# A change to a kernel

A Trainium2 kernel in raw Bass. Each change is traced through the code before it is run; then its result is given, and at the end why.

## The inputs

From the reference program:

~~~python
D_MODEL = 1024
BATCH = 1
SEQ = 256
DEPTH = 2
CHUNK = 64
Q_BLOCK = 128
HEAD_DIM = 64
HEADS_FOX = 6
HEADS_SB = 5
HEADS_DSA = 5
IDX_HEADS = 8
IDX_DIM = 64
DSA_TOPK_MAX = 256
D_FF = 4 * D_MODEL
PLE_DIM = 256
ROPE_THETA = 10000.0
LN_EPS = 1e-5
N_BRANCH = 3
NEG = -1e30
DEEPNORM_ALPHA = (2 * DEPTH) ** 0.25
DEEPNORM_BETA = (8 * DEPTH) ** -0.25
W_FOX = HEADS_FOX * HEAD_DIM
W_SB = HEADS_SB * HEAD_DIM
W_DSA = HEADS_DSA * HEAD_DIM
IN_SPLITS = (W_FOX, W_FOX, W_FOX, HEADS_FOX,
             W_SB, W_SB, W_SB,
             W_DSA, HEAD_DIM, HEAD_DIM,
             IDX_HEADS * IDX_DIM, IDX_DIM, IDX_HEADS,
             N_BRANCH * D_MODEL)
C_IN = sum(IN_SPLITS)
GRID_W = 64
CTX_LEN = 256
N_MIXERS = 4
N_MOD = 9
D_FF_2 = 2816
EPS = 1e-6
ROPE_BASE = 10000.0
ROPE_DIM = 64
NEG_INF = -1e30
MLA_HEADS = 8
MLA_Q_RANK = 512
MLA_KV_RANK = 256
MLA_NOPE = 128
MLA_ROPE = ROPE_DIM
MLA_V = 128
SWA_Q_HEADS = 16
SWA_KV_HEADS = 4
SWA_GROUP = SWA_Q_HEADS // SWA_KV_HEADS
def setup_inputs(seed=0):
    out = dict(first_inputs(seed))
    for name, value in second_inputs(seed + 1).items():
        if name != "x":
            out[name + "_2"] = value
    return out
def setup_inputs(seed=0):
    import zlib
    import numpy as np
    out = dict(_drawn_inputs(seed))
    spreads = {}
    factors = {'b_forget': 2.977,
     'mod_b_2': 2.841,
     'norm_g_2': 8.0,
     'final_norm_g_2': 2.775,
     'mla_q_norm_2': 8.0,
     'mla_kv_norm_2': 8.0,
     'swa_sink_2': 8.0}
    for name, (base, spread) in spreads.items():
        noise = np.random.default_rng([zlib.crc32(name.encode()), seed]).standard_normal(out[name].shape)
        drawn = base * np.exp(spread * noise) if base else spread * noise
        out[name] = jnp.asarray(drawn.astype(out[name].dtype))
    for name, factor in factors.items():
        out[name] = (out[name] * factor).astype(out[name].dtype)
    return out
~~~

## The kernel

This version passes the check below. Parts that the changes do not touch are left out, as marked.

~~~python
from contextlib import ExitStack
import concourse.bass as bass
import concourse.mybir as mybir
import numpy as np
F32 = mybir.dt.float32
F32R = mybir.dt.float32r
ALU = mybir.AluOpType
ACT = mybir.ActivationFunctionType
AX = mybir.AxisListType
EXP_LN_SET = 6
P = 128
D = 1024
KT = D // P
S = 256
LAYERS = 2
DH = 64
HALF = 64
W_FOX, W_SB, W_DSA = 6 * DH, 5 * DH, 5 * DH
IDX_HEADS = 8
# ... lines 20 to 33 left out
TOPK = min(256, S // 4)
# ... lines 35 to 48 left out
SLOTS = 3
CHUNK = 2048
# ... lines 51 to 65 left out
FF_COL, IW_COL = 64, 70
QK_ORDER = [0, 6, 5, 7, 8, 9, 1, 2, 3, 4]
# ... lines 68 to 79 left out
MOD_GROUP = 6
# ... lines 81 to 88 left out
def attention_script():
    n = len(HEADS)
    out = [("decay", a) for a in range(2)]
    index, rounds = iter(range(IDX_HEADS)), iter(range(TOPK // 8))
# ... lines 93 to 138 left out
    out, after = [], FFN_MOD_AFTER[FFN_MODS[unit][0]]
# ... lines 140 to 145 left out
HALVES = [slice(0, S), slice(S, 2 * S)]
# ... lines 147 to 154 left out
def swa_end(unit):
    t, half = swa_place(unit[0])
# ... lines 157 to 188 left out
class Counts:
# ... lines 190 to 197 left out
    def next(self, sem, k=1):
        self.seen[sem] = self.seen.get(sem, 0) + k
        return self.value(sem, self.seen[sem])
    def did(self, sem, k=1):
        self.made[sem] = self.made.get(sem, 0) + k
        self.last = sem
        return k
    def own(self):
        return self.value(self.last, self.made[self.last])
    def credit(self, sem, k=1):
        self.eng.sem_inc(sem, k)
        self.made[sem] = self.made.get(sem, 0) + k
    def passes(self, name, times, *rings):
        before = dict(self.seen), dict(self.made), [r.used for r in rings]
# ... lines 212 to 250 left out
def constants():
# ... lines 252 to 294 left out
    _a = 0
    for _name, _n in _group.items():
        CONST_AT[_name] = (_a, _n)
        _a += _n
# ... lines 299 to 305 stand in the diff
            'abs_ready': 5,
            'arg_ready': 5,
            'bf_in': 16,
            'c_in': 16,
            'centred': 16,
            'chunk_used': 72,
            'd_free': 56,
# ... lines 313 to 325 left out
            'lo_made': 72,
# ... lines 327 to 337 left out
            'p_room': 1,
# ... lines 339 to 341 left out
            's_free': 26,
# ... lines 343 to 358 left out
def build(nc, dram, out, per_pass, measured):
    ctx = ExitStack()
    with ctx:
        def sem(name):
            return ctx.enter_context(nc.semaphore(name))
# ... lines 364 to 370 left out
        raw = [fixed(f"raw{s}", [P, CHUNK]) for s in range(SLOTS)]
        w_hi = [fixed(f"w_hi{s}", [P, CHUNK], F32R) for s in range(SLOTS)]
        w_lo = [fixed(f"w_lo{s}", [P, CHUNK], F32R) for s in range(SLOTS)]
        xs = fixed("xs", [P, KT, 2 * S])
        cst = fixed("cst", [P, N_FIXED])
        phase = fixed("phase", [P, N_PHASE])
# ... lines 377 to 416 left out
        x_hi = at("x_hi", 0, [P, KT, S], F32R)
# ... lines 418 to 439 left out
        rows_a = at("rows_a", 32, [P, P])
        rows_m = at("rows_m", 33, [P, LAYERS, P])
        rows_d = at("rows_d", 35, [P, P])
        x_tok = at("x_tok", 40, [P, 2, D])
# ... lines 444 to 448 left out
        for (l, which), (h_off, un_off) in UNIT_OFFSETS.items():
# ... lines 450 to 481 left out
        neg_tri, neg_ones, row_mask, sb_mask, idx_mask = (
            const(phase, n) for n in ("neg_tri", "neg_ones", "row_mask", "sb_mask", "idx_mask"))
        cos_a, sin_a, cos_b, sin_b = (const(phase, n) for n in ("cos_a", "sin_a", "cos_b", "sin_b"))
        cos_2, sin_2, win_mask, sel, fold_2 = (const(phase, n) for n in ("cos_2", "sin_2", "win_mask", "sel", "fold_2"))
# ... lines 486 to 488 left out
        landed = [sem(f"landed{s}") for s in range(SLOTS)]
        hi_made, lo_made, chunk_used = sem("hi_made"), sem("lo_made"), sem("chunk_used")
        raw_set = sem("raw_set")
        consts_in, rows_in, x_in, c_in, bf_in, p_in, phase_in = (
            sem(n) for n in ("consts_in", "rows_in", "x_in", "c_in", "bf_in", "p_in", "phase_in"))
        d_full, d_free = sem("d_full"), sem("d_free")
        a_full, a_free = sem("a_full"), sem("a_free")
        s_full, s_free = sem("s_full"), sem("s_free")
        t_full, t_free = sem("t_full"), sem("t_free")
        v_full, v_free = sem("v_full"), sem("v_free")
        apart = sem("apart")
        v_step, a_step = sem("v_step"), sem("a_step")
        x_ready, x_hi_made, x_lo_made = sem("x_ready"), sem("x_hi_made"), sem("x_lo_made")
        inputs_ready, sum_ready, scaled = sem("inputs_ready"), sem("sum_ready"), sem("scaled")
        x_tile, tile_squared, acc_ready = sem("x_tile"), sem("tile_squared"), sem("acc_ready")
        cond_exp, cond_ready, cond_made = (sem(n) for n in ("cond_exp", "cond_ready", "cond_made"))
        mod_in, mod_full = sem("mod_in"), sem("mod_full")
        mod_summed, sums_used, rows_copied, cols_full = sem("mod_summed"), sem("sums_used"), sem("rows_copied"), sem("cols_full")
        p_room, p_copied, p_hi_made, p_lo_made = (sem(n) for n in ("p_room", "p_copied", "p_hi_made", "p_lo_made"))
# ... lines 508 to 520 left out
        u_ready, h_hi_made, h_lo_made = sem("u_ready"), sem("h_hi_made"), sem("h_lo_made")
        unit_ready, unit_hi_made, unit_lo_made = sem("unit_ready"), sem("unit_hi_made"), sem("unit_lo_made")
        c_tile, q_ready = sem("c_tile"), sem("q_ready")
        turn_full = sem("turn_full")
# ... lines 525 to 530 stand in the diff
            c = Counts(sp, per_pass, measured)
            n = [0]
            def slot_free():
                kind, k = RING_ORDER[n[0] - SLOTS] if n[0] >= SLOTS else ("main", n[0] - SLOTS)
                if kind == "main":
                    sp.wait_ge(lo_made, c.value(lo_made, k + 1 + SLOTS))
                else:
                    sp.wait_ge(mod_summed, k + 1)
            def chunk(pieces):
                s = n[0] % SLOTS
                slot_free()
                for k, (dst, src) in enumerate(pieces(raw[s])):
                    last = k == len(pieces(raw[s])) - 1
                    sp.dma_start(dst, src).then_inc(landed[s], c.did(landed[s], LANDED - 16 * k if last else 16))
                n[0] += 1
            def view(slot, kt, width):
                return slot[:, 0:kt * width].rearrange("p (k n) -> p k n", k=kt)
# ... lines 548 to 570 stand in the diff
                def qkv(pieces):
                    return lambda slot: [(view(slot, KT, 256)[:, :, a:a + w],
                                          w_in[:, b:b + w].rearrange("(k p) n -> p k n", p=P)) for a, b, w in pieces]
                def up(b, half):
                    src, cols = ups[b], slice(512 * half, 512 * half + 512)
                    if b == 0:
                        return whole(src[:, cols], 3, 512)
                    return lambda slot: [
                        (view(slot, 3, 512)[:, 0:2, :], src[0:256, cols].rearrange("(k p) n -> p k n", p=P)),
                        (view(slot, 3, 512)[HALF * (b - 1):HALF * b, 2, :], src[256:320, cols]),
                        (view(slot, 3, 512)[HALF * (2 - b):HALF * (3 - b), 2, :], dram["constants"][0:HALF, N_FIXED + N_PHASE + N_PHASE2:])]
                def modulation(j):
                    sp.wait_ge(mod_full, c.value(mod_full, j + 1))
                    layer, step, first = MOD_GROUPS1[j // MOD_GROUP]
                    cols = bass.ds(i * (256 * step) + 256 * (first + j % MOD_GROUP), 256)
                    sp.dma_start(mod_slot, dram["mod_w_2"][layer][:, cols].rearrange("(k p) n -> p k n", p=P)
                                 ).then_inc(mod_in, c.did(mod_in, 16))
                for k, (kind, what) in enumerate(MAIN):
# ... lines 589 to 593 left out
                    if k == 62:
                        sp.dma_start(c_tok[:, :, :], dram["ctx_2"][0].rearrange("(t p) d -> p t d", p=P)).then_inc(c_in, c.did(c_in, 16))
                    if k == 6:
                        sp.wait_ge(p_room, c.next(p_room))
                        sp.dma_start(p_tok[:, :, :], dram["p"][i, 0].rearrange("(t p) d -> p t d", p=P)).then_inc(p_in, c.did(p_in, 16))
                        sp.dma_start(bf[FF_COL:FF_COL + 6, :], dram["b_forget"][i].rearrange("(a b) -> a b", b=1)).then_inc(bf_in, c.did(bf_in, 16))
                    if kind in ("qk", "v"):
                        chunk(qkv(QKV_PIECES[what + 10 if kind == "v" else QK_ORDER[what]]))
                    elif kind == "gate":
                        chunk(qkv([(0, GATE + D * what[0] + 256 * what[1], 256)]))
                    elif kind == "up":
                        chunk(up(*what))
                    elif kind == "out":
                        chunk(whole(dram["w_out"][i][:, 256 * what:256 * what + 256], KT, 256))
                    elif kind == "plegate":
                        chunk(whole(dram["w_ple_gate"][i][:, 256 * what:256 * what + 256], KT, 256))
                    elif kind == "ple":
                        chunk(whole(dram["w_ple"][i], 2, D))
# ... lines 612 to 617 left out
            sp.wait_ge(m_lo_made, 4 * LAYERS)
            sp.dma_start(phase[:, 0:N_PHASE2], dram["constants"][:, N_FIXED + N_PHASE:N_FIXED + N_PHASE + N_PHASE2]).then_inc(phase_in, 16)
            sp.dma_start(sink[:, :], dram["swa_sink_2"][0:1, :].to_broadcast([P, SWA_H])).then_inc(phase_in, 16)
# ... lines 621 to 625 left out
            def unit_ffn(l, which):
                w_in, w_out = dram["ffn_w_in_2"][l, which], dram["ffn_w_out_2"][l, which]
                count, layer, first = FFN_MODS[l, which]
                for j in range(2):
                    for kind, k in ffn_stream((l, which)):
                        if kind == "mod":
                            cols = bass.ds(j * (256 * count) + 256 * (first + k - k % 2), 512)
# ... lines 633 to 677 left out
            for t in range(2):
                sp.wait_ge(y_copied, 2 * t + 2)
                sp.dma_start(out[P * t:P * t + P, :], y_tok[:, t, :]).then_inc(stored, 16)
            sp.wait_ge(stored, 32)
        @block.scalar
        def _(act):
            c = Counts(act, per_pass, measured)
            n = [0]
            def prep(upto):
                while n[0] <= min(upto, len(WIDTHS) - 1):
                    s, at = n[0] % SLOTS, RING_PLACE["main", n[0]]
                    act.wait_ge(landed[at % SLOTS], c.value(landed[at % SLOTS], LANDED * (at // SLOTS + 1)))
                    act.wait_ge(chunk_used, c.value(chunk_used, n[0] + 1))
                    middle = WIDTHS[n[0]] // 2
                    for w in (slice(0, middle), slice(middle, 2 * middle)):
                        act.copy(w_hi[s][:, w], raw[at % SLOTS][:, w]).then_inc(hi_made, c.did(hi_made))
                    n[0] += 1
            def do(func, o, i, bias=0.0, scale=1.0, **kw):
                return act.activation(o, i, func, bias=bias, scale=scale, **kw)
            def split_hi(dst, src, ready, made):
                act.wait_ge(ready, c.next(ready))
                act.wait_ge(c.last, c.own())
                do(ACT.Copy, dst, src).then_inc(made, c.did(made))
            def rstd(v, r):
                act.wait_ge(variance_ready, c.next(variance_ready))
                act.wait_ge(c.last, c.own())
                do(ACT.Ln, r, v).then_inc(a_step, c.did(a_step))
                act.wait_ge(c.last, c.own())
                do(ACT.Exp, r, r, scale=-0.5).then_inc(rstd_made, c.did(rstd_made))
            def layer_norm(g, bias):
                for k in range(KT):
                    act.wait_ge(centred, c.next(centred))
                    do(ACT.Square, sq1[:, k, :], xs[:, k, 0:S]).then_inc(squared, c.did(squared))
                rstd(t1[:, 0, 0:S], t1[:, 1, 0:S])
                for k in range(KT + 2):
                    if k < KT:
                        act.wait_ge(scaled, c.next(scaled))
                        do(ACT.Identity, x_hi[:, k, :], xs[:, k, 0:S], bias=ln_cols[:, bias, k:k + 1]).then_inc(x_hi_made, c.did(x_hi_made))
                    if k >= 2:
                        t = k - 2
                        act.wait_ge(x_lo_made, c.next(x_lo_made))
                        do(ACT.Identity, xs[:, t, 0:S], xs[:, t, 0:S], bias=ln_cols[:, bias, t:t + 1]).then_inc(x_ready, c.did(x_ready))
            a_at = [0]
            used = [0]
            def passed():
                prep(used[0] + 2)
                used[0] += 1
# ... lines 725 to 737 stand in the diff
            def sigmoid(o):
                act.wait_ge(c.last, c.own())
                do(ACT.Exp, o, bank[6 + a_at[0] % 2][:, :].rearrange("p (t s) -> p t s", t=2), scale=-1.0).then_inc(a_free, c.did(a_free))
                act.wait_ge(c.last, c.own())
                do(ACT.Ln, o, o, bias=one).then_inc(a_step, c.did(a_step))
                act.wait_ge(c.last, c.own())
                do(ACT.Exp, o, o, scale=-1.0).then_inc(gate_made, c.did(gate_made))
            c.seen[x_lo_made] = KT
            for i in c.passes("layers", LAYERS):
                a_at[0] = 0
                m = 0
                def forget_logs():
                    act.wait_ge(ff_abs, c.next(ff_abs))
                    fr = slice(FF_COL, FF_COL + 6)
                    act.wait_ge(c.last, c.own())
                    do(ACT.Exp, logit[1][fr, 0:S], logit[0][fr, 0:S], scale=-1.0).then_inc(a_step, c.did(a_step))
                    act.wait_ge(c.last, c.own())
                    do(ACT.Ln, logit[1][fr, 0:S], logit[1][fr, 0:S], bias=one[fr, :]).then_inc(ff_log, c.did(ff_log))
# ... lines 756 to 764 left out
                for what, a in SCRIPT:
                    if what in ("score", "turn"):
                        kind, h = HEADS[a]
                    if what == "out":
                        act.wait_ge(v_full, c.next(v_full, 2))
                        for rows, x, t in out_places(a):
                            do(ACT.Copy, o_hi[rows, x, t, :], bank[3][rows, 0:S]).then_inc(o_hi_made, c.did(o_hi_made))
                    elif what == "score" and kind != "sb":
# ... lines 773 to 775 left out
                        do(ACT.Exp, L[:, 0:128], L[:, 0:128], bias=st[:, 2:3], scale=SCALE, accum_out=st[:, 4:5]).then_inc(exp_made, c.did(exp_made))
                        do(ACT.Exp, L[:, 128:384], L[:, 128:384], bias=st[:, 3:4], scale=SCALE,
                           accum_out=st[:, 5:6]).then_inc(exp_made, c.did(exp_made))
                    elif what == "score":
                        act.wait_ge(abs_ready, c.next(abs_ready))
                        act.wait_ge(c.last, c.own())
                        do(ACT.Exp, soft[a % 3], soft[a % 3], scale=-1.0).then_inc(a_step, c.did(a_step))
                        act.wait_ge(c.last, c.own())
                        do(ACT.Ln, soft[a % 3], soft[a % 3], bias=one).then_inc(log_made, c.did(log_made))
                    elif what == "turn" and kind == "sb":
                        act.wait_ge(arg_ready, c.next(arg_ready))
                        act.wait_ge(c.last, c.own())
                        do(ACT.Exp, turned_w[a % 2], turned_w[a % 2]).then_inc(stick_ready, c.did(stick_ready))
                    elif what == "index":
# ... lines 790 to 792 left out
                        do(ACT.Relu, soft[a % 2], bank[6 + a_at[0] % 2][:, 0:384]).then_inc(a_free, c.did(a_free))
# ... lines 794 to 826 left out
                for k in range(16):
# ... lines 828 to 833 left out
                    do(ACT.Relu, t1[:, k % 2, :], bank[6 + a_at[0] % 2][:, :]).then_inc(a_free, c.did(a_free))
# ... lines 835 to 848 left out
            def square_tile(t, width):
                act.wait_ge(x_tile, c.next(x_tile))
                do(ACT.Square, acc[:, 0, 0:width] if t == 0 else sqt[:, t % 2, 0:width], xs[:, t, 0:width]).then_inc(tile_squared, c.did(tile_squared))
# ... lines 852 to 906 left out
            def soft_attention(units, scale, hi, ends, with_sink):
                for s in range(len(units) + 4):
# ... lines 909 to 915 left out
                    if s < len(units):
                        act.wait_ge(logits_ready, c.next(logits_ready))
                        st, L, b = stat[s % 3], prob[s % 3], score_banks[s % 4]
                        h, part = units[s]
                        if part < 2:
# ... lines 921 to 923 left out
                            if with_sink:
                                act.wait_ge(c.last, c.own())
                                do(ACT.Exp, st[:, 5:6], sink[:, h:h + 1], bias=st[:, 2:3]).then_inc(exp_made, c.did(exp_made))
# ... lines 927 to 932 left out
            def rank_hi(ks):
                for k in ks:
                    act.wait_ge(u_ready, c.next(u_ready))
                    dst = cq_hi[:, k, :] if k < 4 else ckv_hi[:, k - 4, :]
                    do(ACT.Copy, dst, cqkv[:, k, :]).then_inc(h_hi_made, c.did(h_hi_made))
            def mla():
                c.seen[a_full] += 2
                a_at[0] += 2
                for k in range(6):
# ... lines 942 to 944 left out
                    do(ACT.Square, acc[:, k // 4, :] if k in (0, 4) else sqt[:, k % 2, :], cqkv[:, k, :]).then_inc(tile_squared, c.did(tile_squared))
# ... lines 946 to 975 left out
            def first_squares(s, ts):
                for t in ts:
                    dst = sq_all[:, t, HALVES[s]] if t else acc[:, 0, HALVES[s]]
                    do(ACT.Square, dst, xs[:, t, HALVES[s]]).then_inc(tile_squared, c.did(tile_squared))
# ... lines 980 to 995 left out
        def _(dve):
            c = Counts(dve, per_pass, measured)
            n, used = [0], [0]
            def prep(upto):
                while n[0] <= min(upto, len(WIDTHS) - 1):
                    s, r = n[0] % SLOTS, RING_PLACE["main", n[0]] % SLOTS
                    middle = WIDTHS[n[0]] // 2
                    for half, w in enumerate((slice(0, middle), slice(middle, 2 * middle))):
                        dve.wait_ge(hi_made, c.value(hi_made, 2 * n[0] + half + 1))
                        signal = lo_made if half else v_step
                        dve.tensor_tensor(w_lo[s][:, w], raw[r][:, w], w_hi[s][:, w].bitcast(F32), ALU.subtract).then_inc(signal, c.did(signal))
                    n[0] += 1
            def passed():
                prep(used[0] + 2)
# ... lines 1010 to 1026 left out
            def bump(sem):
                dve.wait_ge(c.last, c.own())
                dve.sem_inc(sem, 1)
                c.made[sem] = c.made.get(sem, 0) + 1
# ... lines 1031 to 1037 left out
                a_at[0] += 1
                return bank[6 + (a_at[0] - 1) % 2]
            def s_bank():
                s_at[0] += 1
# ... lines 1042 to 1065 stand in the diff
            dve.wait_ge(c.last, c.own())
            copy(cols_a[:, :], b[:, 0:120]).then_inc(v_step, c.did(v_step))
            copy(cols_mod[:, :, :], b[:, 120:264].rearrange("p (l t) -> p l t", l=2)).then_inc(v_step, c.did(v_step))
            copy(cols_d[:, :], b[:, 264:286]).then_inc(d_free, c.did(d_free))
            dve.wait_ge(c.last, c.own())
            copy(cond[:, :, :], cols_d[:, 6:22].rearrange("p (c k) -> p c k", c=2)).then_inc(cond_ready, c.did(cond_ready))
            prep(1)
            e = t3[:, 0, 0:16].rearrange("p (c k) -> p c k", c=2)
            dve.wait_ge(cond_exp, c.next(cond_exp))
            dve.wait_ge(c.last, c.own())
            ts(e, e, 1.0, None, ALU.add).then_inc(v_step, c.did(v_step))
            dve.wait_ge(c.last, c.own())
# ... lines 1078 to 1084 stand in the diff
                bump(variance_ready)
            def refine(v, r, w):
                dve.wait_ge(rstd_made, c.next(rstd_made))
                dve.wait_ge(c.last, c.own())
# ... lines 1089 to 1093 left out
            def add_up(t):
# ... lines 1095 to 1097 left out
                tt(x_sum, xs[:, 0, 0:S] if t == 1 else x_sum, xs[:, t, 0:S], ALU.add).then_inc(v_step, c.did(v_step))
            def layer_norm(g, bias, meanwhile=None):
                bump(sum_ready)
                dve.wait_ge(s_full, c.next(s_full))
                b = s_bank()
                for k in range(KT):
                    if k == 0:
                        dve.wait_ge(c.last, c.own())
                    stt(xs[:, k, 0:S], b[:, 0:S], -1.0 / D, xs[:, k, 0:S], ALU.mult, ALU.add).then_inc(centred, c.did(centred))
                bump(s_free)
# ... lines 1108 to 1111 left out
                variance(t1[:, 0, 0:S], b, D, LN_EPS)
# ... lines 1113 to 1116 left out
                for k in range(KT + 1):
                    if k < KT:
                        stt(xs[:, k, 0:S], xs[:, k, 0:S], ln_cols[:, g, k:k + 1], t1[:, 1, 0:S], ALU.mult, ALU.mult).then_inc(scaled, c.did(scaled))
                    if k:
                        dve.wait_ge(x_hi_made, c.next(x_hi_made))
                        stt(x_lo[:, k - 1, :], xs[:, k - 1, 0:S], ln_cols[:, bias, k - 1:k], x_hi[:, k - 1, :].bitcast(F32),
                            ALU.add, ALU.subtract).then_inc(x_lo_made, c.did(x_lo_made))
            c.seen[mod_full] = 1
            def mod_row(q):
                dve.wait_ge(mod_full, c.next(mod_full))
                b = d_bank()
                if q % MOD_GROUP:
                    dve.wait_ge(c.last, c.own())
                    tt(mod_rows[:, :], b[:, 0:256], mod_rows[:, :], ALU.add).then_inc(d_free, c.did(d_free))
                else:
                    copy(mod_rows[:, :], b[:, 0:256]).then_inc(d_free, c.did(d_free))
# ... lines 1133 to 1139 left out
            def mod_sum(q):
# ... lines 1141 to 1143 left out
                dve.wait_ge(landed[at % SLOTS], LANDED * (at // SLOTS + 1))
# ... lines 1145 to 1159 left out
            for i in c.passes("layers", LAYERS):
# ... lines 1161 to 1164 left out
                def mod(m):
                    if m in MOD_TURN:
                        layer, step, first = MOD_GROUPS1[MOD_TURN.index(m)]
                        dve.wait_ge(d_full, c.next(d_full))
                        add_columns(layer, i, step, first, d_bank()).then_inc(d_free, c.did(d_free))
                    if m in MOD_AFTER:
                        mod_row(MOD_AFTER.index(m))
                def up_done(w):
                    b, half = w
                    dve.wait_ge(gate_made, c.next(gate_made, 2))
                    for q in range(2):
                        t = 4 * half + 2 * q
# ... lines 1177 to 1179 left out
                        tt(g, pair(d_bank()[:, :]), g, ALU.mult).then_inc(d_free, c.did(d_free))
# ... lines 1181 to 1188 left out
                fr = slice(FF_COL, FF_COL + 6)
                z, w, cum = qk[fr, T_SK4, :], logit[1][fr, 0:S], chosen[fr, 0:S]
                def forget(k):
# ... lines 1192 to 1203 left out
                    elif k == 4:
# ... lines 1205 to 1208 left out
                        copy(iwt[:, :, :], b[:, 16:16 + 2 * BOTH].rearrange("p (t c) -> p t c", t=2)[:, :, IW_COL - FF_COL:]).then_inc(s_free, c.did(s_free))
                def turned_tiles(k):
                    t, cnt, nth = ROTATED[k]
                    turn = t2[:, nth % 2, 0:cnt * S].rearrange("p (t s) -> p t s", t=cnt)
# ... lines 1213 to 1218 stand in the diff
                        tt(turn[:, j, :], b[:, S * j:S * j + S], sn, ALU.mult).then_inc(signal, c.did(signal))
                    for j in range(cnt):
                        tt(qk[:, t + j, :], qk[:, t + j, :], cs, ALU.mult).then_inc(v_step, c.did(v_step))
                    dve.wait_ge(c.last, c.own())
                    tt(qk[:, t:t + cnt, :], qk[:, t:t + cnt, :], turn, ALU.add).then_inc(roped, c.did(roped))
                def projected(k):
                    t = 2 * QK_ORDER[k]
# ... lines 1226 to 1228 left out
                    copy(qk[:, t:t + 2, :], pair(d_bank()[:, :])).then_inc(d_free, c.did(d_free))
# ... lines 1230 to 1233 left out
                for k in range(5):
                    projected(k)
                    if k == 0:
                        for part in (o_hi, o_lo):
                            dve.memset(part[HALF:P, 1, 2, :].bitcast(F32), 0.0).then_inc(v_step, c.did(v_step))
# ... lines 1239 to 1241 left out
                copy(t3[:, 0, :], bank[2][:, :]).then_inc(t_free, c.did(t_free))
                bump(p_room)
                bump(p_copied)
# ... lines 1245 to 1248 left out
                def values(k):
                    dve.wait_ge(c.last, c.own())
                    dve.wait_ge(d_full, c.next(d_full))
                    copy(v_tok[:, :, 256 * k:256 * k + 256], pair(d_bank()[:, :])).then_inc(d_free, c.did(d_free))
# ... lines 1253 to 1256 left out
                queries = ((0, slice(0, 128)), (1, slice(128, 384)))
                for what, a in SCRIPT:
                    if what in ("score", "norm", "turn"):
                        kind, h = HEADS[a]
                    if what == "out":
                        dve.wait_ge(v_full, c.next(v_full, 2))
                        places = out_places(a)
                        for k, (rows, x, t) in enumerate(places):
                            dve.wait_ge(o_hi_made, c.next(o_hi_made))
                            signal = v_step if k < len(places) - 1 else v_free
                            tt(o_lo[rows, x, t, :], bank[3][rows, 0:S], o_hi[rows, x, t, :].bitcast(F32), ALU.subtract).then_inc(signal, c.did(signal))
                    elif what == "decay":
# ... lines 1269 to 1272 left out
                        stt(decay[:, a % 2, 128:384], b[:, 0:256], -1.0 / SCALE, row_mask, ALU.mult, ALU.add).then_inc(d_free, c.did(d_free))
                    elif what == "score" and kind != "sb":
                        dve.wait_ge(s_full, c.next(s_full))
                        b, L, st = s_bank(), logit[a % 3], stat[a % 3]
                        if kind == "fox":
                            dve.wait_ge(c.last, c.own())
                            stt(L[:, 0:128], b[:, 0:128], cq8[:, 0, h:h + 1], decay[:, a % 2, 0:128], ALU.add, ALU.add).then_inc(v_step, c.did(v_step))
                            stt(L[:, 128:384], b[:, 128:384], cq8[:, 1, h:h + 1], decay[:, a % 2, 128:384], ALU.add, ALU.add).then_inc(s_free, c.did(s_free))
                        else:
                            dve.wait_ge(c.last, c.own())
                            tt(L, b[:, 0:384], chosen[:, :], ALU.add).then_inc(s_free, c.did(s_free))
# ... lines 1284 to 1288 left out
                    elif what == "score":
# ... lines 1290 to 1293 left out
                        stt(z[:, 256:384], b[:, 256:384], SCALE, sb_mask[:, 0:128], ALU.mult, ALU.add).then_inc(s_free, c.did(s_free))
# ... lines 1295 to 1308 left out
                    elif what == "turn":
                        dve.wait_ge(t_full, c.next(t_full))
                        if kind != "sb":
                            dve.wait_ge(c.last, c.own())
                            copy(turned_w[a % 2], bank[2][:, 0:384]).then_inc(t_free, c.did(t_free))
                        else:
                            dve.wait_ge(c.last, c.own())
                            tt(turned_w[a % 2], bank[2][:, 0:384], logit[a % 3], ALU.add).then_inc(t_free, c.did(t_free))
# ... lines 1317 to 1326 left out
                    elif what == "topk":
                        settle_apart()
                        for q, cols in queries:
                            dve.max(top8[:, q, :], score[:, cols]).then_inc(v_step, c.did(v_step))
# ... lines 1331 to 1442 left out
            def h_steps(l, j, s, steps):
                cols = HALVES[s]
# ... lines 1445 to 1469 left out
            def residual_half(t, s, b, sem):
                cols = HALVES[s]
# ... lines 1472 to 1575 left out
            def soft_attention(units, scale, hi, lo_part, ends, with_sink, meanwhile=None):
                for s in range(len(units) + 4):
                    if s < len(units):
                        h, part = units[s]
# ... lines 1580 to 1700 left out
            def swa():
# ... lines 1702 to 1727 left out
                def values(s):
                    if s in (0, 2):
                        dve.wait_ge(d_full, c.next(d_full))
                        copy(vw[:, s:s + 2, :], pair(d_bank()[:, :])).then_inc(d_free, c.did(d_free))
# ... lines 1732 to 1781 left out
        def _(pe):
# ... lines 1783 to 1806 left out
            def chunk():
                s = n[0] % SLOTS
                pe.wait_ge(lo_made, c.value(lo_made, n[0] + 1 + SLOTS))
# ... lines 1810 to 1822 left out
            def x_tiles(hi, lo, kt, cols=slice(0, S)):
                return [(k, (hi[:, k, cols], lo[:, k, cols])) for k in range(kt)]
            c.credit(chunk_used, SLOTS)
            c.credit(mod_full)
            pe.wait_ge(consts_in, 16)
            def inputs(src, qs=range(4)):
                for q in qs:
                    pe.wait_ge(rd.free, rd.awaited())
                    b = rd.claim()
                    for j in range(4):
                        k, t = 2 * q + j // 2, j % 2
# ... lines 1834 to 1840 stand in the diff
            mm(b[:, 0:120], rows_a[0:120, :], ident[0:120, 0:120], True, True, transpose=True)
# ... lines 1842 to 1849 stand in the diff
                inputs(c_tok, qs)
            def layer_norm_sums(meanwhile=None):
                pe.wait_ge(sum_ready, c.next(sum_ready))
# ... lines 1853 to 1863 left out
            def as_made(o, w, x, made, give=None, per=1):
                for k, r in x:
                    if k % per == 0:
                        pe.wait_ge(made, c.next(made))
# ... lines 1868 to 1873 stand in the diff
                span = P // COL_GROUPS
                for k in range(KT):
                    strip = slice(span * (k % COL_GROUPS), span * (k % COL_GROUPS + 1))
                    mm(b[strip, 0:256], cond_st[:, at + span * k:at + span * k + span], w[:, k, :], k < COL_GROUPS, k >= KT - COL_GROUPS,
                       mod_full if k == KT - 1 else None)
                rows_at[0] = rd.used
            def mod_turn():
                pe.wait_ge(d_free, c.value(d_free, rows_at[0] + 1))
# ... lines 1882 to 1887 left out
            for i in c.passes("layers", LAYERS, *rings):
                m = 0
                tiles_before = rv.used
                def done(m):
# ... lines 1892 to 1894 left out
                    if m in MOD_AFTER:
                        pe.wait_ge(mod_in, c.next(mod_in, 16))
                        mod_product(MOD_AFTER.index(m), mod_slot)
# ... lines 1898 to 1904 left out
                def up_chunk(w):
                    b, half = w
                    if half == 0:
                        pe.wait_ge(v_free, c.value(v_free, tiles_before + (3, 6, 8)[b] + 1))
                    w = parts(chunk(), 3, 512)
                    for q in range(2):
                        pe.wait_ge(rd.free, rd.awaited())
                        d = rd.claim()
                        for t in range(2):
                            for k in range(3):
                                cols = slice(P * (2 * q + t), P * (2 * q + t) + P)
# ... lines 1916 to 1933 left out
                def rotated(k):
                    t, cnt, _ = ROTATED[k]
                    pe.wait_ge(d_free, c.value(d_free, copied[t // 2] + 1))
# ... lines 1937 to 1940 left out
                for k in range(10):
# ... lines 1942 to 1950 left out
                    copied[QK_ORDER[k]] = rd.used
# ... lines 1952 to 1957 left out
                def values(w):
                    pe.wait_ge(rd.free, rd.awaited())
                    b = rd.claim()
                    for t in range(2):
                        for kk in range(KT):
                            toks = slice(P * t, P * t + P)
                            product(b[:, S * t:S * t + S], (x_hi[:, kk, toks], x_lo[:, kk, toks]),
                                    [q[:, kk, :] for q in w], kk == 0, kk == KT - 1,
                                    d_full if t and kk == KT - 1 else None)
# ... lines 1967 to 1972 stand in the diff
                    if what == "decay":
                        pe.wait_ge(rd.free, rd.awaited())
                        b = rd.claim()
                        mm(b[:, 0:S], ident[fr, FF_COL + a:FF_COL + a + 1].to_broadcast([6, P]), cum, True, True, d_full)
                    elif what == "score_pair":
                        steps = []
                        for kind, h in HEADS[a:a + 2]:
                            tq, tk, half, _ = head_place(kind, h)
                            hp = slice(HALF * half, HALF * half + HALF)
# ... lines 1982 to 2006 left out
                    elif what == "weigh_pair":
# ... lines 2008 to 2014 left out
                        for k in range(2):
                            for x, (kind, h) in enumerate(pair):
                                vcol, rows = head_place(kind, h)[3], slice(HALF * x, HALF * x + HALF)
                                wt = turned_w[(a + x) % 2]
                                cols, used = ((slice(0, 256), slice(0, 256)), (slice(128, 256), slice(256, 384)))[k]
# ... lines 2020 to 2086 left out
            pe.wait_ge(phase_in, 48)
# ... lines 2088 to 2129 left out
            def tail(w6, w7, x, middle, between):
                def half(o, w, s, give, at=None):
# ... lines 2132 to 2147 left out
            def turn_part(t):
                pe.wait_ge(y_scaled, c.next(y_scaled))
                for half in range(2):
                    mm(bank[y_banks[half][t // 4]][:, P * (t % 4):P * (t % 4) + P], y_part[t % 4][:, P * half:P * half + P], ident, True, True,
                       y_turned if half else None, transpose=True)
# ... lines 2153 to 2254 left out
            def mla():
# ... lines 2256 to 2305 left out
                def score(banks, pair):
                    part = pair[0][1]
# ... lines 2308 to 2350 left out
            def swa():
# ... lines 2352 to 2403 left out
                def score(banks, pair):
                    both = []
                    for b, (h, part) in zip(banks, pair):
                        t, half = swa_place(h)
                        both.append((b, t, h // (2 * SWA_H // SWA_KV), slice(HALF * half, HALF * half + HALF), slice(P * part, P * part + P)))
                    part = pair[0][1]
# ... lines 2410 to 2417 left out
                def weigh(wts, pair):
                    part = pair[0][1]
# ... lines 2420 to 2454 left out
def kernel(**inputs):
# ... lines 2456 to 2458 left out
    arrays, dram = {}, {}
    for name in INPUTS:
        arrays[f"in_{name}"] = np.ascontiguousarray(inputs[name])
        dram[name] = nc.dram_tensor(f"in_{name}", arrays[f"in_{name}"].shape, F32, kind="ExternalInput").ap()
    table = constants()
    arrays["constants"] = np.concatenate([table[k] for g in (FIXED_CONSTS, PHASE1_CONSTS, PHASE2_CONSTS) for k in g], 1)
    dram["constants"] = nc.dram_tensor("constants", arrays["constants"].shape, F32, kind="ExternalInput").ap()
# ... lines 2466 to 2471 left out
~~~

## The check

Each version is built for the chip and then run in the instruction-level simulator with its race detector on. The run must end, and the outputs must be finite and agree with the reference within bounds. A version can fail by a data race, a semaphore race, a deadlock, NaN or inf, wrong values, a read of memory that it has not written, or a refusal by the build. The simulator fills memory that was never written with NaN and refuses most reads of bytes that still belong to an earlier tile.

## Change 1, to the kernel above

~~~diff
--- before.py
+++ after.py
@@ -299,7 +299,7 @@
 N_FIXED = sum(FIXED_CONSTS.values())
 N_PHASE = sum(PHASE1_CONSTS.values())
 N_PHASE2 = sum(PHASE2_CONSTS.values()) - 512
-N_ROWS_DMA = 4 * LAYERS + LAYERS + 1 + LAYERS + 4
+N_ROWS_DMA = 4 * LAYERS + 1 + 1 + 1 + 4
 PER_PASS = {'layers': {'a_free': 40,
             'a_full': 40,
             'a_step': 24,
@@ -525,6 +525,7 @@
         o_full, o_free = sem("o_full"), sem("o_free")
         y_scaled, y_turned = sem("y_scaled"), sem("y_turned")
         stored, y_copied = sem("stored"), sem("y_copied")
+        x_rest_in = sem("x_rest_in")
         block = ctx.enter_context(nc.Block())
         @block.sync
         def _(sp):
@@ -548,23 +549,8 @@
             def whole(src, kt, width):
                 return lambda slot: [(view(slot, kt, width), src.rearrange("(k p) n -> p k n", p=P))]
             sp.dma_start(cst[:, :], dram["constants"][:, 0:N_FIXED]).then_inc(consts_in, 16)
-            sp.dma_start(x_tok[:, :, :], dram["x"][0].rearrange("(t p) d -> p t d", p=P)).then_inc(x_in, 16)
-            rows = 0
-            for l in range(LAYERS):
-                for name in ("ln1_g", "ln1_b", "ln2_g", "ln2_b"):
-                    sp.dma_start(rows_a[rows:rows + KT, :], dram[name][l].rearrange("(t p) -> t p", p=P)).then_inc(rows_in, 16)
-                    rows += KT
-            for l in range(LAYERS):
-                sp.dma_start(rows_a[rows:rows + 24, :], dram["norm_g_2"][l].rearrange("a (t p) -> (a t) p", p=P)).then_inc(rows_in, 16)
-                rows += 24
-            sp.dma_start(rows_a[rows:rows + KT, :], dram["final_norm_g_2"].rearrange("(t p) -> t p", p=P)).then_inc(rows_in, 16)
-            for l in range(LAYERS):
-                sp.dma_start(rows_m[0:72, l, :], dram["mod_b_2"][l].rearrange("(t p) -> t p", p=P)).then_inc(rows_in, 16)
-            sp.dma_start(rows_d[0:4, :], dram["mla_q_norm_2"][0].rearrange("(t p) -> t p", p=P)).then_inc(rows_in, 16)
-            sp.dma_start(rows_d[4:6, :], dram["mla_kv_norm_2"][0].rearrange("(t p) -> t p", p=P)).then_inc(rows_in, 16)
-            sp.dma_start(rows_d[6:14, :], dram["c_2"][0].rearrange("(t p) -> t p", p=P)).then_inc(rows_in, 16)
-            sp.dma_start(rows_d[14:22, :], dram["c_ctx_2"].rearrange("(t p) -> t p", p=P)).then_inc(rows_in, 16)
-            sp.dma_start(phase[:, :], dram["constants"][:, N_FIXED:N_FIXED + N_PHASE]).then_inc(phase_in, 16)
+            for cols, arrived in ((slice(0, D // 2), x_in), (slice(D // 2, D), x_rest_in)):
+                sp.dma_start(x_tok[:, :, cols], dram["x"][0][:, cols].rearrange("(t p) d -> p t d", p=P)).then_inc(arrived, 16)
             sp.wait_ge(raw_set, c.value(raw_set, 1))
             for i in c.passes("layers", LAYERS):
                 w_in, ups = dram["w_in"][i], [dram[k][i] for k in ("w_up_fox", "w_up_sb", "w_up_dsa")]
@@ -725,13 +711,34 @@
             def load_exp_and_ln():
                 act.add_instruction(mybir.InstLoadActFuncSet(
                     act_func_set_id=EXP_LN_SET, name=nc.get_next_instruction_name(), engine=mybir.EngineType.Activation))
+            def small_tables():
+                rows = 0
+                for l in range(LAYERS):
+                    for name in ("ln1_g", "ln1_b", "ln2_g", "ln2_b"):
+                        act.dma_start(rows_a[rows:rows + KT, :], dram[name][l].rearrange("(t p) -> t p", p=P)).then_inc(rows_in, 16)
+                        rows += KT
+                act.dma_start(rows_a[rows:rows + 24 * LAYERS, :], dram["norm_g_2"].rearrange("l a (t p) -> (l a t) p", p=P)).then_inc(rows_in, 16)
+                rows += 24 * LAYERS
+                act.dma_start(rows_a[rows:rows + KT, :], dram["final_norm_g_2"].rearrange("(t p) -> t p", p=P)).then_inc(rows_in, 16)
+                act.dma_start(rows_m[0:72, :, :], dram["mod_b_2"].rearrange("l (t p) -> t l p", p=P)).then_inc(rows_in, 16)
+                act.dma_start(rows_d[0:4, :], dram["mla_q_norm_2"][0].rearrange("(t p) -> t p", p=P)).then_inc(rows_in, 16)
+                act.dma_start(rows_d[4:6, :], dram["mla_kv_norm_2"][0].rearrange("(t p) -> t p", p=P)).then_inc(rows_in, 16)
+                act.dma_start(rows_d[6:14, :], dram["c_2"][0].rearrange("(t p) -> t p", p=P)).then_inc(rows_in, 16)
+                act.dma_start(rows_d[14:22, :], dram["c_ctx_2"].rearrange("(t p) -> t p", p=P)).then_inc(rows_in, 16)
+                act.dma_start(phase[:, :], dram["constants"][:, N_FIXED:N_FIXED + N_PHASE]).then_inc(phase_in, 16)
+            def first_hi(q):
+                act.wait_ge(inputs_ready, c.next(inputs_ready))
+                for k in (2 * q, 2 * q + 1):
+                    do(ACT.Copy, x_hi[:, k, :], xs[:, k, 0:S]).then_inc(x_hi_made, c.did(x_hi_made))
             c.credit(a_free)
             load_exp_and_ln()
+            small_tables()
+            first_hi(0)
+            prep(0)
+            for q in range(1, 4):
+                first_hi(q)
+            prep(1)
             act.wait_ge(raw_set, 1)
-            act.wait_ge(inputs_ready, c.next(inputs_ready))
-            for k in range(KT):
-                do(ACT.Copy, x_hi[:, k, :], xs[:, k, 0:S]).then_inc(x_hi_made, c.did(x_hi_made))
-            prep(1)
             act.wait_ge(cond_ready, c.next(cond_ready))
             act.wait_ge(c.last, c.own())
             do(ACT.Exp, t3[:, 0, 0:16].rearrange("p (c k) -> p c k", c=2), cond[:, :, :], scale=-1.0).then_inc(cond_exp, c.did(cond_exp))
@@ -1042,24 +1049,28 @@
                 return bank[(s_at[0] - 1) % 2]
             def pair(t):
                 return t.rearrange("p (t s) -> p t s", t=2)
-            for s in range(SLOTS):
-                dve.memset(raw[s][:, :], 0.0).then_inc(v_step, c.did(v_step))
+            c.credit(lo_made, SLOTS)
+            for s in (d_free, s_free, t_free, v_free, p_room):
+                c.credit(s)
+            part = QK_ORDER.index(5)
+            idle_cols = raw[part][:, :].rearrange("p (k n) -> p k n", k=KT)[:, :, IW_COL + IDX_HEADS:P]
+            dve.memset(idle_cols, 0.0).then_inc(v_step, c.did(v_step))
             dve.memset(one, 1.0).then_inc(v_step, c.did(v_step))
-            dve.wait_ge(c.last, c.own())
             dve.memset(cond_st[:, :], 0.0).then_inc(v_step, c.did(v_step))
             dve.wait_ge(c.last, c.own())
-            c.credit(lo_made, SLOTS)
-            for s in (d_free, s_free, t_free, v_free, p_room, raw_set):
-                c.credit(s)
+            c.credit(raw_set)
             c.seen[a_free] = 1
             def inputs(half, qs=range(4)):
                 for q in qs:
                     dve.wait_ge(d_full, c.next(d_full))
                     b = d_bank()
                     copy(xs[:, 2 * q:2 * q + 2, half * S:half * S + S], pair(b[:, :])).then_inc(d_free, c.did(d_free))
-            inputs(0)
-            bump(inputs_ready)
+            for q in range(4):
+                inputs(0, (q,))
+                bump(inputs_ready)
             for k in range(KT):
+                if k == 1:
+                    prep(0)
                 lo(x_lo[:, k, :], xs[:, k, 0:S], x_hi[:, k, :], x_hi_made, x_lo_made)
             dve.wait_ge(d_full, c.next(d_full))
             b = d_bank()
@@ -1078,7 +1089,6 @@
             recip(e, e).then_inc(v_step, c.did(v_step))
             dve.wait_ge(c.last, c.own())
             tt(cond_cols, cond[:, :, :], e, ALU.mult).then_inc(cond_made, c.did(cond_made))
-            dve.wait_ge(phase_in, 16)
             def variance(v, b, cnt, eps):
                 dve.wait_ge(c.last, c.own())
                 ts(v, b[:, 0:v.shape[-1]], 1.0 / cnt, eps, ALU.mult, ALU.add).then_inc(s_free, c.did(s_free))
@@ -1213,6 +1223,7 @@
                     dve.wait_ge(s_full, c.next(s_full))
                     b = s_bank()
                     cs, sn = (cos_a, sin_a) if t == T_SQ4 else (cos_b, sin_b)
+                    dve.wait_ge(phase_in, 16)
                     for j in range(cnt):
                         dve.wait_ge(c.last, c.own())
                         signal = s_free if j == cnt - 1 else v_step
@@ -1834,7 +1845,9 @@
                         mm(b[:, P * j:P * j + P], src[:, t, P * k:P * k + P], ident, True, True,
                            d_full if j == 3 else None, transpose=True)
             pe.wait_ge(x_in, 16)
-            inputs(x_tok)
+            inputs(x_tok, range(0, 2))
+            pe.wait_ge(x_rest_in, 16)
+            inputs(x_tok, range(2, 4))
             pe.wait_ge(rows_in, 16 * N_ROWS_DMA)
             pe.wait_ge(rd.free, rd.awaited())
             b = rd.claim()
@@ -1842,8 +1855,6 @@
             for l in range(LAYERS):
                 mm(b[:, 120 + 72 * l:192 + 72 * l], rows_m[0:72, l, :], ident[0:72, 0:72], True, True, transpose=True)
             mm(b[:, 264:286], rows_d[0:22, :], ident[0:22, 0:22], True, True, d_full, transpose=True)
-            pe.wait_ge(phase_in, 16)
-            pe.wait_ge(cond_made, c.next(cond_made))
             def context(qs):
                 if qs[0] == 0:
                     pe.wait_ge(c_in, c.next(c_in, 16))
@@ -1868,6 +1879,7 @@
                     product(o, [t[:, k, 0:P] for t in w], r, k == 0, k == len(x) - 1, give if k == len(x) - 1 else None)
             rows_at = [0]
             def mod_product(q, w):
+                pe.wait_ge(cond_made, 1)
                 pe.wait_ge(rd.free, rd.awaited())
                 b = rd.claim()
                 at = 2 * (MOD_GROUP - 1 - q % MOD_GROUP)
@@ -1967,6 +1979,7 @@
                 values(parts(chunk(), KT, 256))
                 done(m)
                 m += 1
+                pe.wait_ge(phase_in, 16)
                 for what, a in SCRIPT:
                     if what == "turn":
                         kind, h = HEADS[a]
~~~

### Trace

1. The diff, in order.
 - `N_ROWS_DMA` goes from 4·2+2+1+2+4 = 17 to 4·2+1+1+1+4 = 15.
 - A new semaphore `x_rest_in` is added.
 - SP loses the row-table and phase DMAs. `x_tok` is loaded in two column halves.
 - ACT gains `small_tables()` (rows_a, rows_m, rows_d, phase) and `first_hi(q)`, four waits on `inputs_ready`. `prep(0)` moves between them and the `raw_set` wait moves down.
 - DVE drops the full memset of `raw[0..2]` for one strip of one slot, moves the credits, bumps `inputs_ready` four times, runs `prep(0)` at k == 1, and moves its `phase_in` wait into `turned_tiles`.
 - PE splits `inputs(x_tok)`, loses its `phase_in` and `cond_made` waits after the row transposes, and gains `cond_made` in `mod_product` and `phase_in` before the SCRIPT loop.

2. Does the row count match the DMAs? The loop issues 2·4 = 8, then norm_g_2 1, final norm 1, mod_b 1, and rows_d 4, which makes 15. Each adds 16 to `rows_in`, so PE waits for 240, the full total. A shared semaphore is safe here because only the full sum is awaited; the Trainium skill (DMA: Bandwidth & Descriptors) says only the full increments prove that data landed. Closed by `pe.wait_ge(rows_in, 16 * N_ROWS_DMA)`.

3. Shapes of the merged DMAs. rows runs 0..64 after the LN tables. norm_g_2 as `(l a t) p` gives 2·24 = 48 rows in l-major order, the old order, at 64..112. The final norm takes 112..120, and PE transposes `rows_a[0:120, :]`. mod_b_2 is 9·1024 = 72·128 per layer; `t l p` is [72, 2, 128], equal to `rows_m[0:72, :, :]`. Each tensor keeps the partition in dim 0. No cast occurs, so the ACT queue is legal for them.

4. `x_tok` halves. SP writes columns 0..511 under `x_in` and 512..1023 under `x_rest_in`. PE `inputs` has k = 2q + j//2. For q = 0, 1 the tiles are k = 0..3, columns 0..511; for q = 2, 3 they are k = 4..7, columns 512..1023. Each group follows its own wait of 16, with one DMA per semaphore. Closed.

5. Do the ACT DMAs hit live memory? The offsets are rows_a 32, rows_m 33, rows_d 35, x_tok 40, x_hi 0. rows_m is 1 KiB and fits between 33 and 35 with a unit of 512 B or more. x_hi is 8 KiB, at most 16 such units, so it ends by 16. The early x_hi writes of `first_hi(0)` therefore miss the rows and x_tok. phase is a fixed buffer.

6. `inputs_ready` counting. DVE: for q = 0..3, `inputs(0, (q,))` then `bump`. The bump waits on `c.last` = d_free at `c.own()`, so the copy of tiles 2q and 2q+1 has completed. `c.made[d_free]` includes the credit, since `credit` adds to made, so the value agrees. ACT: `first_hi(q)` waits for q + 1 and reads exactly tiles 2q, 2q+1. There are four increments and four waits. Any other engine waiting on this semaphore would be in unprinted lines.

7. Is there a cycle between ACT and DVE? ACT order: first_hi(0) (x_hi_made 1, 2), prep(0), first_hi(1..3), prep(1), raw_set, cond_ready. DVE order: four inputs, lo k = 0 (x_hi_made 1), prep(0) (hi_made 1, 2), lo k = 1..7, row copies, cond_ready, prep(1), cond_exp. ACT prep(0) needs landed[0], which needs SP past `raw_set`, which DVE gives before any input, and `chunk_used` 1, which PE credits before its inputs. DVE prep(0) needs only ACT prep(0), which beyond those needs only inputs_ready 1. ACT prep(1) needs landed[1] and chunk_used 2, both available. The row copies need PE after rows_in, whose DMAs ACT issued before everything else. No cycle.

8. Does the moved `lo_made` credit break slot reuse? The credit sets made to 3. prep(0) makes 4, prep(1) makes 5. SP chunk 3 waits for 4 if the chunk three places earlier is main 0, and PE chunk 0 waits for 4. The numbers agree, and both `prep` counters advance 0 then 1 on both engines, so `n[0]` never repeats a chunk.

9. Early credits of d_free, s_free, t_free, v_free and p_room. The first four guard PSUM banks that hold nothing yet. p_room lets SP write p_tok at k == 6. Can that overtake the reading of rows or x_tok? Before k == 6, SP has issued chunk 4, whose slot needs lo_made 5, that is DVE prep(1). DVE reaches it after consuming the row transposes' d_full. Closed by `prep(1)` standing after `copy(cols_d...)`.

10. Could unmemset raw bytes be read as NaN? The slots are [P, 2048]. The first three main chunks are qk positions 0, 1, 2, namely chunks 0, 6, 5. `part = QK_ORDER.index(5)` = 2. The strip is columns 78..128 of each of 8 blocks of 256, after FF 64..70 and IW 70..78. Are other columns uncovered? Half-tiles of 64 columns: fox q and k 12, sb q 5, sb k 5, dsa q 5, dsa k 1, index q 8, index k 1, the FF/IW half 1, total 38 of 40. Two remain, which duplicates of the two single-key heads would fill. `QKV_PIECES` and `T_SK4` are left out, so this is consistent but not proved. After these three full-width chunks every byte of every slot has been written, so later narrower loads meet finite data. This also needs main 0..2 to be the first three ring places; `RING_ORDER` is left out.

11. Is the strip memset ordered with chunk 2's DMA? Three memsets raise v_step, then `dve.wait_ge(c.last, c.own())`, then `c.credit(raw_set)`. The credits before it do not set `last`. SP waits for raw_set before any chunk. `one` and cond_st are covered by the same wait, and ACT reads `one` only after its retained `act.wait_ge(raw_set, 1)`. ACT's earlier Copies take immediates, and prep(0) reads raw after landed. Closed.

12. cond_st without the early PE wait. The printed PE reader is `mod_product`, now headed by `pe.wait_ge(cond_made, 1)`. cond_made is raised once, so the literal holds in both passes. Could DVE be waiting on PE meanwhile? DVE reaches cond_made through cond_exp from ACT, and what these need from PE, the `chunk_used` credit and the d_full of the input and row transposes, PE gives before any `mod_product`. Closed.

13. phase. It starts with 16 from ACT; SP adds 32 after m_lo_made, and PE later waits for 48. At the waits for 16 only the first DMA can have counted, because SP's second load follows m_lo_made from work done after those waits. DVE reads cos and sin after the wait in `turned_tiles`, and row_mask and the sb mask in SCRIPT after that. PE waits before SCRIPT. Does PE `rotated` or DVE `forget` read phase earlier? Their bodies are left out. The printed phase names are triangles, masks, cos and sin; the triangles and masks suit SCRIPT. Nothing printed reads them sooner.

14. Did removing the PE waits lose an indirect ordering? PE writes only PSUM, and its first products wait for x_lo_made and lo_made. The t3 scratch `e` is next rewritten by DVE much later, behind several own waits. Closed.

15. Forecast: the counts, the halves and the handshake order all close. The riskiest new accesses are the reads of raw slot 2 after the narrow memset, closed by the idle strip 78..128 plus the chunk's pieces, and of phase before its moved waits, closed by `dve.wait_ge(phase_in, 16)` and the PE wait before SCRIPT. What remains is in left-out lines. A pass is expected.

Verdict before the run: it passes the check (chance of passing: 82 in 100).

### Result

The version passed the check. It also gave the right result on a Trainium2 chip.

## Why change 1 passed

A near version failed with a semaphore race:

~~~text
SemaphoreRace: PE (I-12178) waits for semaphore $109 x_in >= 16, which can be met by SP (I-154) (incremented it to 16) and also by SP (I-155) (incremented it to 32): on hardware the wait may pass after either.
~~~

From that version to this one:

~~~diff
--- before.py
+++ after.py
@@ -526,4 +526,5 @@
         y_scaled, y_turned = sem("y_scaled"), sem("y_turned")
         stored, y_copied = sem("stored"), sem("y_copied")
+        x_rest_in = sem("x_rest_in")
         block = ctx.enter_context(nc.Block())
         @block.sync
@@ -549,6 +550,6 @@
                 return lambda slot: [(view(slot, kt, width), src.rearrange("(k p) n -> p k n", p=P))]
             sp.dma_start(cst[:, :], dram["constants"][:, 0:N_FIXED]).then_inc(consts_in, 16)
-            for cols in (slice(0, D // 2), slice(D // 2, D)):
-                sp.dma_start(x_tok[:, :, cols], dram["x"][0][:, cols].rearrange("(t p) d -> p t d", p=P)).then_inc(x_in, 16)
+            for cols, arrived in ((slice(0, D // 2), x_in), (slice(D // 2, D), x_rest_in)):
+                sp.dma_start(x_tok[:, :, cols], dram["x"][0][:, cols].rearrange("(t p) d -> p t d", p=P)).then_inc(arrived, 16)
             sp.wait_ge(raw_set, c.value(raw_set, 1))
             for i in c.passes("layers", LAYERS):
@@ -1844,7 +1845,8 @@
                         mm(b[:, P * j:P * j + P], src[:, t, P * k:P * k + P], ident, True, True,
                            d_full if j == 3 else None, transpose=True)
-            for half in range(2):
-                pe.wait_ge(x_in, 16 * half + 16)
-                inputs(x_tok, range(2 * half, 2 * half + 2))
+            pe.wait_ge(x_in, 16)
+            inputs(x_tok, range(0, 2))
+            pe.wait_ge(x_rest_in, 16)
+            inputs(x_tok, range(2, 4))
             pe.wait_ge(rows_in, 16 * N_ROWS_DMA)
             pe.wait_ge(rd.free, rd.awaited())
~~~

The change loads `x_tok` in two column halves and lets PE start on the first before the second has landed. In the near version both DMAs raised `x_in`, and PE waited for 16 and then 32. Its message says the wait `x_in >= 16` can be met by SP (I-154) or by SP (I-155).

The Trainium skill (DMA: Bandwidth & Descriptors) gives the hardware reason: when two DMAs in flight share a semaphore, the later one's early engine completions can fill the count. A sum of 16 then does not prove that columns 0 to 511 landed.

This version pairs each half with its own semaphore in `for cols, arrived in ((slice(0, D // 2), x_in), (slice(D // 2, D), x_rest_in))`. PE runs `inputs(x_tok, range(0, 2))` after `pe.wait_ge(x_in, 16)` and `inputs(x_tok, range(2, 4))` after `pe.wait_ge(x_rest_in, 16)`. With `k = 2 * q + j // 2`, the calls read tiles 0 to 3 and 4 to 7, which are columns 0 to 511 and 512 to 1023.

The row tables still share `rows_in`, but PE waits only for the full 16 * 15 = 240, which no proper subset of the 15 DMAs can reach.

The trace in hindsight. The forecast was right, and step 4 decided it: one DMA per semaphore and matching column ranges. Step 2 rightly allowed sharing for a full total.

Step 5 inferred the unit size, and with it the end of `x_hi`, from the printed offsets and shapes, because `at` is left out. Step 10 rested on the left-out `QKV_PIECES` and `RING_ORDER`, and counted 38 of 40 half-tiles without closing the last two. Step 13 left the bodies of `rotated` and `forget` open, and its list of the printed `phase` names is incomplete: `neg_ones`, `sel` and `fold_2` are printed too.

The simulator pass shows no NaN from unset raw columns and no reported race on `phase` in that run. The stated chip run gave the right result, which does not by itself prove every ordering.

To carry over. When one load is split so that a consumer can start on the first part, check that each partial wait has a semaphore that no other DMA in flight raises; a shared one suits a wait for the full sum, or a wait where each increment it did not count is ordered after the wait or after the increments it counted.
